# A change to a kernel

A Trainium2 kernel in Tile. Each change is traced through the code before it is run; then its result is given, and at the end why.

## The inputs

From the reference program:

~~~python
D_MODEL = 1024
BATCH = 1
SEQ = 256
DEPTH = 2
HEAD_DIM = 64
MIX_WIDTH = D_MODEL
FOX_HEADS = MIX_WIDTH // (4 * HEAD_DIM)
MOBA_HEADS = MIX_WIDTH // (4 * HEAD_DIM)
RWKV_HEADS = MIX_WIDTH // (2 * HEAD_DIM)
FOX_WIDTH = FOX_HEADS * HEAD_DIM
MOBA_WIDTH = MOBA_HEADS * HEAD_DIM
RWKV_WIDTH = RWKV_HEADS * HEAD_DIM
RWKV_DECAY_LORA = 64
RWKV_ICLR_LORA = 64
RWKV_GATE_LORA = 160
RWKV_GN_EPS = 64e-5
FOX_IN = 3 * FOX_WIDTH + FOX_HEADS
MOBA_IN = 3 * MOBA_WIDTH
RWKV_IN = 3 * RWKV_WIDTH + RWKV_DECAY_LORA + RWKV_ICLR_LORA + RWKV_GATE_LORA
IN_WIDTH = FOX_IN + MOBA_IN + RWKV_IN
FOX_QBLOCK = 128
MOBA_BLOCK = 256
MOBA_TOPK = 3
MOBA_QCHUNK = 32
ROPE_THETA = 500000.0
ROPE_DIM = HEAD_DIM // 4
FFN_DIM = 2816
MEM_LEN = 256
XATTN_HEADS = 4
XATTN_HEAD_DIM = 128
XATTN_WIDTH = XATTN_HEADS * XATTN_HEAD_DIM
NORM_EPS = 1e-6
DEPTH_2 = 1
CTX_LEN = 256
GRID_W = 64
ATTN_HEADS = 8
ATTN_KV_HEADS = 2
ATTN_GROUP = ATTN_HEADS // ATTN_KV_HEADS
HEAD_DIM_2 = 128
GDN_DK = 128
def setup_inputs(seed=0):
    out = dict(first_inputs(seed))
    for name, value in second_inputs(seed + 1).items():
        if name != "x":
            out[name + "_2"] = value
    return out
def setup_inputs(seed=0):
    import zlib
    import numpy as np
    out = dict(_drawn_inputs(seed))
    spreads = {}
    factors = {'ffn1_norm': 3.985,
     'fox_q_gain': 8.0,
     'fox_k_gain': 8.0,
     'moba_q_gain': 8.0,
     'moba_k_gain': 8.0,
     'rwkv_k_k': 6.419,
     'rwkv_ln_w': 5.803,
     'rwkv_ln_b': 4.765,
     'xattn_norm': 8.0,
     'xattn_mem_norm': 8.0,
     'xattn_q_gain': 8.0,
     'xattn_k_gain': 8.0,
     'ffn2_norm': 4.916,
     'ctx_2': 38.347,
     'c_ctx_2': 20.232,
     'b_mod_2': 14.194,
     'q_norm_w_2': 64.0,
     'k_norm_w_2': 64.0,
     'a_log_2': 10.749,
     'gdn_norm_w_2': 64.0,
     'ffn_conv_b_2': 64.0,
     'dt_bias_2': 3.998,
     'w_pa_2': 4.898,
     'w_up_2': 4.197,
     'ffn_conv_w_2': 4.157,
     'w_down_2': 4.152}
    for name, (base, spread) in spreads.items():
        noise = np.random.default_rng([zlib.crc32(name.encode()), seed]).standard_normal(out[name].shape)
        drawn = base * np.exp(spread * noise) if base else spread * noise
        out[name] = jnp.asarray(drawn.astype(out[name].dtype))
    for name, factor in factors.items():
        out[name] = (out[name] * factor).astype(out[name].dtype)
    return out
~~~

## The kernel

This version passes the check below. Parts that the changes do not touch are left out, as marked.

~~~python
import heapq
import math
from contextlib import ExitStack, nullcontext
import numpy as np
import concourse.bass as bass
import concourse.tile as tile
from concourse import mybir
F32 = mybir.dt.float32
F32R = mybir.dt.float32r
I32 = mybir.dt.int32
U8 = mybir.dt.uint8
AF = mybir.ActivationFunctionType
OP = mybir.AluOpType
AX = mybir.AxisListType
PSUM = bass.MemoryType.PSUM
# ... lines 16 to 24 left out
def _consts():
# ... lines 26 to 55 left out
    u = np.concatenate(lo + [m.T for m in lo] + [strict, incl, strict, incl], 1).astype(np.float32)
# ... lines 57 to 66 left out
def _cols(v):
    return np.asarray(v).reshape(-1, 128).T
# ... lines 69 to 86 left out
def _host(inp):
    a = {}
    fc, _, uc = _consts()
    a["fconst"], a["uconst"], a["axial"] = fc, uc, _axial()
# ... lines 91 to 146 left out
    a["pos"] = np.ascontiguousarray(np.asarray(inp["positions"][0], np.int32).reshape(2, 128).T)
# ... lines 148 to 162 left out
def f2(ap):
    return ap.rearrange("p a b -> p (a b)")
def v4(ps):
    return ps.rearrange("p (a b) -> p a b", a=4)
def v2(ps):
    return ps.rearrange("p (a b) -> p a b", a=2)
def merge(*chains, flags=None):
    flags = set() if flags is None else flags
    now, parked = 0.0, []
    heap = [(c[0], i, c[1]) for i, c in enumerate(chains)]
# ... lines 173 to 217 left out
    def bank(s):
        s.i += 1
        return s.b.bank(s.banks[s.i % len(s.banks)])
    def on(s, banks):
        return Env(s.b, s.pool, banks, s.sfx)
class Builder:
    def __init__(s, tc, ctx, d):
        s.tc, s.nc, s.ctx, s.d = tc, tc.nc, ctx, d
        s.base = ctx.enter_context(tc.tile_pool(name="base", bufs=1))
        s.stage = ctx.enter_context(tc.tile_pool(name="stage", bufs=1))
        s.ps = ctx.enter_context(tc.tile_pool(name="ps", bufs=1, space=PSUM))
        s.sm = ctx.enter_context(tc.tile_pool(name="sm", bufs=1))
        fc, s.coff, uc = _consts()
# ... lines 231 to 234 left out
        s.uc = s.base.tile([128, uc.shape[1]], U8, name="uconst")
# ... lines 236 to 238 left out
        xin = v2(d["x"])
        for hf in range(2):
# ... lines 241 to 245 left out
    def late_consts(s, pool):
        s.nc.sync.dma_start(s.fc[:, 128:], s.d["fconst"][:, 128:])
        s.nc.sync.dma_start(s.prm[:, 8:], s.d["prm"][:, 8:])
        n = s.uc.shape[1]
# ... lines 250 to 254 left out
        s.nc.vector.tensor_copy(s.uc, r[:, :n])
# ... lines 256 to 261 left out
    def act(s, out, in_, func=CP, scale=1.0, bias=0.0, accum=None):
        kw = {} if accum is None else dict(accum_out=accum)
        if func == CP and not isinstance(bias, float):
            func = AF.Identity
        return s.nc.scalar.activation(out, in_, func, scale=scale, bias=bias, **kw)
# ... lines 267 to 283 left out
    def mm(s, out, lhsT, rhs, start=True, stop=True):
        s.last_mm = s.nc.tensor.matmul(out, lhsT, rhs, start=start, stop=stop).ins
    def tr(s, out, in_):
        s.nc.tensor.transpose(out, in_, s.c("ident"))
    def bank(s, i):
        return s.ps.tile([128, 512], F32, name=f"b{i}", bufs=1)
# ... lines 290 to 323 left out
    def gemm_tok(s, w, kts, X, order=None, tail=False, at=None):
        xh, xl = X
        yield from s.turn()
        ps = [s.acc() for _ in range(2)]
        order = order or list(range(kts))
        held = []
        for i in range(0, kts, 2):
# ... lines 331 to 339 left out
            for tb in range(2):
                tk = slice(tb * 128, tb * 128 + 128)
                for i0, kk, (h, l) in held:
                    for j, k in enumerate(kk):
# ... lines 344 to 362 left out
    def gemm_pair(s, w, i, j, X, mid=None):
        yield from s.turn()
        ps = v2(s.acc())
# ... lines 366 to 398 left out
        for hf in range(2):
            s.squares(x, ss, hf)
        return s.root(e, ss, n)
    def part(s, e, x, X, g, kk):
        pt = v2(e.bank())
# ... lines 404 to 416 left out
    def mod_half(s, e, hf, sc):
# ... lines 418 to 421 left out
        for kk in range(2 * hf, 2 * hf + 2):
            pt = v2(e.bank())
# ... lines 424 to 434 left out
        ps = e.bank()
# ... lines 436 to 470 left out
    def scaled_t(s, e, x, dr, kk):
        pt = v2(e.bank())
# ... lines 473 to 488 left out
    def to_chan(s, e, X, src):
        h, l = X
        for k0 in range(0, h.shape[1], 2):
# ... lines 492 to 496 left out
            s.split(f2(h[:, k0:k0 + 2]), f2(l[:, k0:k0 + 2]), pt)
# ... lines 498 to 500 left out
    def ffn(s, wi, wo, g=None):
        x, X = s.x, s.X
        s.banks = (0, 1, 2)
        with s.tc.tile_pool(name="ffn", bufs=1) as pool:
# ... lines 505 to 507 left out
            def swiglu(ps, j):
# ... lines 509 to 513 left out
                s.split(G[0][:, j], G[1][:, j], sg)
            def start():
                s.rows(e, R)
                s.ts(r4, s.nr, 0.25)
                swiglu(first, 0)
            for j0 in (0, 11):
                G = (e.t([128, 11, 256], "gh", F32R), e.t([128, 11, 256], "gl", F32R))
                for j in range(11):
# ... lines 522 to 524 left out
                    else:
                        first = ps
                for hf in range(2):
                    s.hold = j0 > 0
                    at = (4, lambda: s.mod_half(e, 0, 1) if g is None else s.first_half(e, g)) if j0 and hf else None
                    ps = yield from s.gemm_tok(wo[hf][:, j0 * 512:(j0 + 11) * 512], 11, G, at=at)
# ... lines 531 to 548 left out
    def inverse(s, e, N, W, lows, pace=(1.0, 1.0)):
        nc = s.nc
        hs = [slice(0, 4), slice(4, 8)]
        c32 = e.t([128, 8, 32], "iv_c")
        for hf, sl in enumerate(hs):
            src = N[:, sl]
            if not lows[hf]:
                ps = e.bank()
                for j in range(4):
                    s.tr(ps[:, j * 128:j * 128 + 128], N[:, 4 * hf + j])
                src = v4(ps)
            for q in range(4):
                r = slice(32 * q, 32 * q + 32)
                s.act(c32[r, sl], src[r, :, r])
        NC = e.t([128, 8, 16], "iv_n")
        s.stt(NC, c32[:, :, :16], s.c("m01")[:, 0:1], s.c("e16")[:, None, :].to_broadcast([128, 8, 16]), OP.mult, OP.add)
        s.stt(NC, c32[:, :, 16:], s.c("m01")[:, 1:2], NC, OP.mult, OP.add)
        yield 2.5
        AR = e.t([128, 16, 8, 16], "iv_tz")
        nc.vector.memset(AR[:, 15, :, 15], 1.0)
        for j in range(15):
            nc.vector.stream_shuffle(AR[:, j, :, j:], NC[:, :, j:], [j] * 16 + [16 + j] * 16)
        yield 3.0 * pace[0]
        X = e.t([128, 16, 8], "iv_x")
        P = e.t([128, 16, 8], "iv_p")
        s.act(X, s.c("e16")[:, :, None].to_broadcast([128, 16, 8]))
        for i in range(1, 16):
            s.mul(P[:, :i + 1], AR[:, :i + 1, :, i], X[:, :i + 1])
            s.red(X[:, i], P[:, :i + 1].rearrange("p j u -> p u j"))
            if i % 2 == 0:
                yield 1.2 * pace[0]
        TZ = e.t([128, 16, 128], "iv_tz")
        T, Z = TZ[:, :8], TZ[:, 8:]
        for hf, sl in enumerate(hs):
            a, b = (W, T) if lows[hf] else (T, W)
            s.mul(a[:, sl].rearrange("p u (b i) -> p u b i", b=8),
                  X[:, :, sl].rearrange("p i u -> p u i")[:, :, None, :].to_broadcast([128, 4, 8, 16]),
                  s.c("bm")[:, None, :, None].to_broadcast([128, 4, 8, 16]))
            nc.vector.transpose(b[:, sl], a[:, sl])
        yield 3.0 * pace[0]
        odd = lambda ap, hf: ap.rearrange("p (b k i) -> p b k i", k=2, i=16)[:, :, 0 if lows[hf] else 1]
        for hf, sl in enumerate(hs):
            ps = e.bank()
            for j in range(4):
                s.mm(ps[:, j * 64:j * 64 + 64].rearrange("p (b i) -> p b i", i=16), N[:, 4 * hf + j], odd(T[:, 4 * hf + j], hf))
            s.act(Z[:, sl, :64], v4(ps[:, :256]))
        yield 1.5 * pace[1]
        for hf, sl in enumerate(hs):
            m = 0 if lows[hf] else 256
            ps = e.bank()
            for j in range(4):
                s.mm(ps[:, j * 64:j * 64 + 64], W[:, 4 * hf + j], Z[:, 4 * hf + j, :64])
            tv = T[:, sl].rearrange("p u (b k i) -> p u b k i", k=2, i=16)[:, :, :, 0 if lows[hf] else 1]
            nc.vector.copy_predicated(tv, odd(s.uc[:, m:m + 128], hf)[:, None].to_broadcast([128, 4, 4, 16]),
                                      ps[:, :256].rearrange("p (u b i) -> p u b i", u=4, i=16))
        yield 1.5 * pace[1]
        for hf, sl in enumerate(hs):
            nc.vector.transpose(W[:, sl], T[:, sl])
# ... lines 607 to 647 stand in the diff
        pf = s.base.tile([128, 2], F32, name="pos_f")
        s.nc.vector.tensor_copy(pf, s.pi)
        s.rope = s.base.tile([128, 2, 2, 8], F32, name="rope")
        ang, n = e.m([128, 2, 8], "rp_a"), e.m([128, 2, 8], "rp_n")
        for tb in range(2):
            s.ts(ang[:, tb], s.c("invf"), pf[:, tb:tb + 1])
        hi = float(np.float32(6.28125))
        mid = float(np.float32(np.round((TWO_PI - hi) * 2.0 ** 19) / 2.0 ** 19))
        lo = float(np.float32(TWO_PI - hi - mid))
        magic = 12582912.0
        for j, ph in enumerate((0.25, 0.0)):
            o = s.rope[:, j]
            s.ts(n, ang, 1.0 / TWO_PI, ph, OP.mult, OP.add)
            s.ts(n, n, magic, op0=OP.add)
            s.ts(n, n, -magic, op0=OP.add)
            s.stt(o, n, -hi, ang, OP.mult, OP.add)
            s.stt(o, n, -mid, o, OP.mult, OP.add)
            s.stt(o, n, -lo, o, OP.mult, OP.add)
            if ph:
                s.ts(o, o, math.pi / 2, op0=OP.add)
            s.ts(o, o, math.pi, -math.pi, OP.min, OP.max)
            s.act(o, o, AF.Sin)
    def mixer(s, l):
        x, d = s.x, s.d
        with s.tc.tile_pool(name="mix", bufs=1) as pool:
            s.banks = (0, 1)
            e = Env(s, pool, (2, 3), "r")
            m = {"X": s.X, "flags": set(), "R": e.t([128, 256], "R")}
            omu = e.t([128, 15], "omu")
            s.ts(omu, s.p(f"mu_{l}"), -1.0, 1.0, OP.mult, OP.add)
            m["omu"] = omu
            m["a0h"] = e.t([128, 4], "a0h")
            s.ts(m["a0h"], s.p(f"a0_{l}"), 0.5)
            yield from s.lora_gemm(e, l, m)
            flags = m["flags"]
            chains = [(0.0, s.rwkv(e, Env(s, pool, (4, 5), "q"), l, 0, m)),
                      (START[0], s.foxmoba(Env(s, pool, (6, 7), "x"), l, m)),
                      (START[1], s.rwkv(e, Env(s, pool, (4, 5), "p"), l, 1, m)),
                      (START[1], s.mix_out(l, m))]
            yield from merge(*chains, flags=flags)
    def mix_out(s, l, m):
        d, x, flags = s.d, s.x, m["flags"]
        for f in ("z1", "fmgemm", "inv1"):
            yield f
        ps = None
        for i, (f, k0) in enumerate((("y0", 0), ("y2", 2), ("y6", 6), ("y4", 4))):
            yield f
            ps = ps or [[s.bank(2 * hf + tb) for tb in range(2)] for hf in range(2)]
            xh, xl = m["Y"]
            for hf in range(2):
                h, w = s.piece(d[f"mo_{l}"][hf][:, k0 * 512:k0 * 512 + 1024], 1024)
                for tb in range(2):
                    tk = slice(tb * 128, tb * 128 + 128)
# ... lines 701 to 720 left out
        ps = s.bank(5)
# ... lines 722 to 729 left out
        ps = s.scale(p2, m)
# ... lines 731 to 739 left out
    def foxmoba(s, e, l, m):
# ... lines 741 to 743 left out
        ps = yield from s.gemm_tok(d[f"mia_{l}"][2], 8, X)
        after = s.last_mm
# ... lines 746 to 752 left out
        s.add(u, v2(pf[:, :8]), s.p(f"fb_{l}")[:, None, :].to_broadcast([128, 2, 4]))
        s.ts(u, u, -1.0)
        lf = e.t([128, 2, 4], "flf")
        s.softplus(e, f2(lf), f2(u), 8)
# ... lines 757 to 761 left out
        for i in range(2):
# ... lines 763 to 768 left out
            s.act(f2(pos[:, 2 * i:2 * i + 2]), pc)
        mask = s.c("causal")[:, None, 128:].to_broadcast([128, 4, 128])
        s.add(pos[:, :, 128:], pos[:, :, 128:], mask)
        for a in range(2):
# ... lines 773 to 776 left out
                s.act(q[:, tb], ps[tb], scale=s.nr[:, tb:tb + 1])
                sq = s.sm.tile([128, 512], F32, name="sq", bufs=1)
                s.act(sq, q[:, tb], AF.Square)
                s.red(ssq[:, tb], sq.rearrange("p (h e) -> p h e", h=8))
            if a == 1:
                flags.add("fmgemm")
            yield 1.0
            sf = f2(ssq)
            s.ts(sf, sf, 1.0 / 64, EPS, OP.mult, OP.add)
            r = v2(s.rsqrt(e, sf, 16))
            rq = e.t([128, 2, 4], "rq")
            s.ts(rq, r[:, :, :4], 0.125)
            yield 3.0
            for tb in range(2):
                k3 = q[:, tb, 256:].rearrange("p (h e) -> p h e", h=4)
                s.mul(k3, k3, r[:, tb, 4:, None].to_broadcast([128, 4, 64]))
                if a == 1:
                    for w in range(2):
                        z4 = q[:, tb, w * 256:w * 256 + 256].rearrange("p (h e) -> p h e", h=4)
                        s.mul(z4, z4, mg[:, None, w * 64:w * 64 + 64].to_broadcast([128, 4, 64]))
                    z = q[:, tb].rearrange("p (h e) -> p h e", h=8)
                    cs = s.rope[:, 0, tb, None, :].to_broadcast([128, 8, 8])
                    sn = s.rope[:, 1, tb, None, :].to_broadcast([128, 8, 8])
                    w = e.t([128, 4, 8, 8], "rot")
                    s.mul(w[:, 0], z[:, :, 0:8], cs)
                    s.mul(w[:, 1], z[:, :, 8:16], sn)
                    s.mul(w[:, 2], z[:, :, 8:16], cs)
                    s.mul(w[:, 3], z[:, :, 0:8], sn)
                    s.sub(z[:, :, 0:8], w[:, 0], w[:, 1])
                    s.add(z[:, :, 8:16], w[:, 2], w[:, 3])
            yield 2.0 + 4.0 * a
            qT = e.t([128, 4, 256], "qkT")
            for i in range(2):
                pt = e.bank()
                for j in range(2):
                    for tb in range(2):
                        s.tr(pt[:, j * 256 + tb * 128:j * 256 + tb * 128 + 128],
                             q[:, tb, (2 * i + j) * 128:(2 * i + j) * 128 + 128])
                o = f2(qT[:, 2 * i:2 * i + 2])
                if a == 0:
                    s.act(o, pt, scale=s.p(f"f{'qk'[i]}_{l}"))
                else:
                    s.act(o, pt)
            yield 2.0
            if a == 0:
                O = e.t([128, 2, 256], "fmo")
            else:
                yield "z1"
                if "Y" not in m:
                    m["Y"] = s.X
                s.split(m["Y"][0][:, 0:2], m["Y"][1][:, 0:2], O)
                flags.add("y0")
# ... lines 829 to 841 stand in the diff
                            b = s.c("causal")[:, 256 - n:]
                        s.stt(sc[:, h], o, rq[:, qb, h:h + 1], b, OP.mult, OP.add)
                if a == 0 and qb == 0:
                    s.add(sc, sc, mask)
                return sc
            def softmax(sc):
                mx = e.m([128, 4], "sm_mx")
                s.red(mx, sc, OP.max)
                s.ts(mx, mx, -1.0)
                su = e.m([128, 4], "sm_su")
                for h in range(4):
                    s.act(sc[:, h], sc[:, h], AF.Exp, bias=mx[:, h:h + 1], accum=su[:, h:h + 1])
                s.nc.vector.reciprocal(su, su)
                for h in range(4):
                    s.act(sc[:, h], sc[:, h], scale=su[:, h:h + 1])
            def values(qb, sc):
                PT = e.t([128, 2, 4, 128], "PT")
                for kb in range(qb + 1):
                    pt = e.bank()
                    for h in range(4):
                        s.tr(pt[:, h * 128:h * 128 + 128], sc[:, h, kb * 128:kb * 128 + 128])
                    s.act(f2(PT[:, kb]), pt)
# ... lines 864 to 874 stand in the diff
                    s.act(O[:, :, tk], v2(po[:, :256]))
                else:
                    s.split(m["Y"][0][:, 6:8, tk], m["Y"][1][:, 6:8, tk], v2(po[:, :256]))
                yield 2.0
            for qbs in ((0,), (1,)) if a == 0 else ((0, 1),):
                sc = [scores(qb) for qb in qbs]
                for t in sc:
                    yield 3.0
                    softmax(t)
                yield 5.0
                for qb, t in zip(qbs, sc):
                    yield from values(qb, t)
        flags.add("y6")
    def rwkv(s, e, ec, l, gi, m):
        d, nc, X, flags = s.d, s.nc, m["X"], m["flags"]
        gc = slice(gi * 256, gi * 256 + 256)
        ci = lambda nm, ct: s.p(f"{nm}_{l}")[:, 2 * gi + ct:2 * gi + ct + 1]
        t = ec.t
        def pair(i):
            return s.gemm_pair(d[f"mib_{l}"], i + 2 * gi, i + 2 * gi + 1, X)
        def zgemm(nm, i, nb, ps=None):
            ps = ps or (yield from pair(i))
            s.scale(ps, m)
            z = t([128, 2, 256], "rz" + nm, bufs=nb)
            for ct in range(2):
                s.shift(z[:, ct], ps[:, ct], l, m, i + 2 * gi + ct)
            return z
        if gi:
            yield "k0"
        pk = yield from pair(4)
        w2 = t([65, 256], "w2")
        nc.sync.dma_start(w2, d[f"w2_{l}"][:, gc])
        a2 = t([128, 256], "a2")
        nc.sync.dma_start(a2[64:128], d[f"a2_{l}"][:, gc])
        a = t([128, 2, 256], "ra", bufs=2)
        E = t([128, 2, 2, 256], "rE", bufs=2)
        E2 = t([128, 2, 256], "rE2", bufs=2)
        dS = t([128, 2], "rdS", bufs=2)
        ps = v2(ec.bank())
        for tb in range(2):
            s.mm(ps[:, tb], m["th"][:, tb * 128:tb * 128 + 128], w2)
        sig = t([128, 2, 256], "rkx")
        s.sigmoid(sig, ps)
        ps = v2(ec.bank())
        for ct in range(2):
            s.mm(ps[:, ct], a2[64:128, ct * 128:ct * 128 + 128], m["zw"][64:128])
        for ct in range(2):
            s.sigmoid(a[:, ct], ps[:, ct], m["a0h"][:, 2 * gi + ct:2 * gi + ct + 1])
        yield 1.0
        zk = yield from zgemm("k", 4, 2, pk)
        for ct in range(2):
            ps = ec.bank()
            for c in range(2):
                s.mm(ps[:, c * 256:c * 256 + 256], sig[:, c, ct * 128:ct * 128 + 128], s.c("tri"))
            p4 = ps.rearrange("p (c k t) -> p c k t", c=2, k=2)
            for k, (sl, sg) in enumerate(((0, 1.0), (1, 1.0), (1, -1.0))):
                s.act(v2(E[:, k, ct] if k < 2 else E2[:, ct]), p4[:, :, sl], AF.Exp, scale=sg)
            s.act(dS[:, ct:ct + 1], p4[:, 1, 0, 0:1], AF.Exp, scale=-1.0)
        kx = t([128, 2, 256], "rkx")
        for ct in range(2):
            s.ts(kx[:, ct], zk[:, ct], ci("kk", ct))
        sq = t([128, 2, 256], "rsq", bufs=2)
        s.act(sq, kx, AF.Square)
        n = s.head_sums(ec, sq, None)
        s.ts(n, n, 1e-24, op0=OP.max)
        yield 3.0
        n = s.rsqrt(ec, n, 8)
        yield 3.0
        ps = s.spread(ec, n)
        s.mul(kx, kx, v2(ps))
        km = t([128, 2, 256], "rsq", bufs=2)
        oka = t([128, 2], "oka")
        s.ts(oka, s.p(f"ka_{l}")[:, 2 * gi:2 * gi + 2], -1.0, 1.0, OP.mult, OP.add)
        for ct in range(2):
            s.act(km[:, ct], a[:, ct], scale=ci("ka", ct), bias=oka[:, ct:ct + 1])
        s.mul(dS, dS, E[:, 1, :, 127])
        s.stt(a, a, -1.0, kx)
        s.mul(a, a, E2)
        s.mul(E[:, 0], E[:, 0], kx)
        s.mul(zk, zk, km)
        flags.add(f"k{gi}")
        yield 3.0
        nb, kt = a, zk
        st = {}
        def inv():
            if gi:
# ... lines 961 to 974 stand in the diff
            yield from s.inverse(e, N, st["W"], (True, True))
            flags.add(f"inv{gi}")
        def rest():
            zr = yield from zgemm("r", 0, 1)
            zv = yield from zgemm("v", 8, 2)
            flags.add(f"z{gi}")
            rkw = t([128, 2, 2], "rkw")
            s.mul(rkw, s.c("ind2")[:, None, :].to_broadcast([128, 2, 2]),
                  s.p(f"rk_{l}")[:, 2 * gi:2 * gi + 2, None].to_broadcast([128, 2, 2]))
            rk = t([128, 2, 256], "rsq", bufs=2)
            s.mul(rk, zr, zk)
            bn = s.head_sums(ec, rk, rkw)
            s.mul(zk, zk, E2)
            s.mul(E[:, 1], E[:, 1], zr)
            vt = t([128, 2, 256], "rvt", bufs=2)
            ps = ec.bank()
            for c in range(2):
                for ct in range(2):
                    s.tr(ps[:, (c * 2 + ct) * 128:(c * 2 + ct) * 128 + 128], zv[:, ct, c * 128:c * 128 + 128])
            s.act(vt, v2(ps))
            yield 3.0
            ps = s.spread(ec, bn)
            s.mul(zv, zv, v2(ps))
            yield 2.0
            st["G"] = []
            for c in range(2):
                if gi:
                    yield f"scan0{c}"
# ... lines 1003 to 1015 stand in the diff
            bk = t([128, 2, 256], "rbk")
            ps = ec.bank()
            for j, src in enumerate((nb, kt)):
                for ct in range(2):
                    s.tr(ps[:, (j * 2 + ct) * 128:(j * 2 + ct) * 128 + 128], src[:, ct, :128])
            s.act(bk, v2(ps))
            st.update(vt=vt, bv=zv, bk=bk)
            yield 1.0
        yield from merge((0.0, inv()), (0.5, rest()), flags=flags)
        if gi:
            yield "scan0"
        W, bk, bv, vt = st["W"], st["bk"], st["bv"], st["vt"]
        g2 = t([128, 256], "g2")
        nc.sync.dma_start(g2, d[f"g2_{l}"][0:128, gc])
        g2b = t([32, 256], "g2b")
        nc.sync.dma_start(g2b, d[f"g2_{l}"][128:160, gc])
        y = t([128, 2, 256], "rzr" if gi else "ry")
        SB = t([128, 2, 128], "rSB")
        for c in range(2):
            cc = slice(c * 128, c * 128 + 128)
            G = st["G"][c]
            Wu = lambda h: W[:, 4 * (h % 2) + c * 2 + h // 2]
            ps = ec.bank()
            if c:
                for ct in range(2):
                    s.mm(ps[:, ct * 128:ct * 128 + 128], E[:, 0, ct, cc], SB[:, ct], ct == 0, False)
            for h in range(4):
                hc = slice(h * 64, h * 64 + 64)
                s.mm(ps[:, hc], G[:, h, 1], vt[:, c, hc], h == 0 and not c, h == 3)
            xx = t([128, 256], "rX")
            s.act(xx, ps[:, :256])
            yield 2.0
            ps = ec.bank()
            for h in range(4):
                hc = slice(h * 64, h * 64 + 64)
                s.mm(ps[:, hc], Wu(h), xx[:, hc])
            U = t([128, 256], "rU")
            s.act(U, ps[:, :256])
            yield 2.0
            if c == 0:
                ps = ec.bank()
                for ct in range(2):
                    o = ps[:, ct * 128:ct * 128 + 128]
                    pc = slice(ct * 128, ct * 128 + 128)
                    s.mm(o, bk[:, 0, pc], U[:, pc], True, False)
                    s.mm(o, bk[:, 1, pc], vt[:, 0, pc], False, True)
                for ct in range(2):
                    s.stt(SB[:, ct], ps[:, ct * 128:ct * 128 + 128], dS[:, ct:ct + 1], s.c("bd"))
                yield 1.0
            ps = ec.bank()
            for ct in range(2):
# ... lines 1067 to 1078 stand in the diff
        flags.add(f"scan{gi}")
        ps = ec.bank()
        s.mm(ps, s.c("bd"), f2(y))
        s.stt(f2(y), ps, -1.0 / 64, f2(y), OP.mult, OP.add)
        s.act(E2, y, AF.Square)
        n = s.head_sums(ec, E2, None)
        s.ts(n, n, 1.0 / 64, 64e-5, OP.mult, OP.add)
        yield 3.0
        n = s.rsqrt(ec, n, 8)
        yield 3.0
        ps = v2(s.spread(ec, n, nb.rearrange("p a (b c) -> p (a b) c", c=64)))
        for ct in range(2):
            s.stt(y[:, ct], y[:, ct], ci("lw", ct), ps[:, ct])
        for ct in range(2):
            s.stt(y[:, ct], y[:, ct], ci("lb", ct), bv[:, ct], OP.add, OP.add)
        ps = v2(ec.bank())
        for ct in range(2):
            s.mm(ps[:, ct], g2[:, ct * 128:ct * 128 + 128], m["zg"], True, False)
            s.mm(ps[:, ct], g2b[:, ct * 128:ct * 128 + 128], m["gs"], False, True)
        s.mul(y, y, ps)
        yield "z1"
        yield "fmgemm"
        if "Y" not in m:
            m["Y"] = s.X
        k0 = 2 + 2 * gi
        s.split(m["Y"][0][:, k0:k0 + 2], m["Y"][1][:, k0:k0 + 2], y)
        yield 3.0
        flags.add(f"y{k0}")
    def head_sums(s, e, sq, indw):
        ps = e.bank()
        for tb in range(2):
            for ct in range(2):
                o = ps[:, tb * 4 + ct * 2:tb * 4 + ct * 2 + 2]
                s.mm(o, sq[:, ct, tb * 128:tb * 128 + 128], s.c("ind2") if indw is None else indw[:, ct])
        n = e.m([128, 8], "hs", 2)
        s.nc.vector.tensor_copy(n, ps[:, :8])
        return n
    def spread(s, e, n, ne=None):
        if ne is None:
            ne = f2(e.t([128, 2, 256], "rsq", bufs=2)).rearrange("p (b c) -> p b c", c=64)
        s.nc.vector.tensor_copy(ne, n[:, :, None].to_broadcast([128, 8, 64]))
        nf = f2(ne)
        ps = e.bank()
        for ct in range(2):
            for tb in range(2):
                s.tr(ps[:, ct * 256 + tb * 128:ct * 256 + tb * 128 + 128], nf[:, tb * 256 + ct * 128:tb * 256 + ct * 128 + 128])
        return ps
    def mem_kv(s, e, l):
        d = s.d
        m = e.t([128, 2, D], "mem")
        s.nc.sync.dma_start(f2(m), d["mem"])
        X = (e.t([128, 8, 256], "sXh", F32R), e.t([128, 8, 256], "sXl", F32R))
        kT, v = e.t([128, 4, 256], "skT"), e.t([128, 2, 512], "sv")
# ... lines 1132 to 1136 left out
        for hf in range(2):
            s.squares(m, ss, hf)
        s.root(e, ss, 2, rm)
        ps = yield from s.gemm_tok(d[f"xkv_{l}"][0], 8, X)
        k = e.t([128, 2, 512], "mk")
        ssq = e.m([128, 2, 4], "mssq")
        for tb in range(2):
# ... lines 1144 to 1146 left out
            s.red(ssq[:, tb], v4(sq))
        yield 2.0
        sf = f2(ssq)
        s.ts(sf, sf, 1.0 / 128, EPS, OP.mult, OP.add)
        r = v2(s.rsqrt(e, sf, 8))
        for tb in range(2):
            k3 = v4(k[:, tb])
            s.mul(k3, k3, r[:, tb, :, None].to_broadcast([128, 4, 128]))
        yield 5.0
        for a in range(2):
# ... lines 1157 to 1161 left out
            s.act(f2(kT[:, 2 * a:2 * a + 2]), pt, scale=s.p(f"xk_{l}"))
        ps = yield from s.gemm_tok(d[f"xkv_{l}"][1], 8, X)
# ... lines 1164 to 1176 left out
    def xattn(s, l, g):
        x, d = s.x, s.d
        kT, v = s.kv
        with s.tc.tile_pool(name="xa", bufs=1) as pool:
# ... lines 1181 to 1185 left out
            for tb in range(2):
# ... lines 1187 to 1189 left out
                s.red(ssq[:, tb], v4(sq))
            yield 12.0
            qT = e.t([128, 4, 256], "xqT")
            for a in range(2):
# ... lines 1194 to 1198 left out
                s.act(f2(qT[:, 2 * a:2 * a + 2]), pt, scale=s.p(f"xq_{l}"))
            sf = f2(ssq)
# ... lines 1201 to 1206 left out
            for i in range(2):
                for qb in range(2):
                    ps = v2(e.bank())
                    P = e.t([128, 2, 256], "xP", bufs=3)
                    for j in range(2):
                        s.mm(ps[:, j], qT[:, 2 * i + j, qb * 128:qb * 128 + 128], kT[:, 2 * i + j])
                    s.attend(e, ps, P, rq[:, qb * 4 + 2 * i:qb * 4 + 2 * i + 2], 2)
                    yield 2.0
                    pt = e.bank()
                    for j in range(2):
                        for kb in range(2):
                            s.tr(pt[:, (j * 2 + kb) * 128:(j * 2 + kb) * 128 + 128], P[:, j, kb * 128:kb * 128 + 128])
                    s.act(PT[:, 2 * i:2 * i + 2, :, qb * 128:qb * 128 + 128], pt.rearrange("p (a b c) -> p a b c", a=2, b=2))
            O = tuple(t[:, 4:] for t in s.X)
            for i in range(2):
                po = e.bank()
                for j in range(2):
                    h = 2 * i + j
                    for kb in range(2):
                        s.mm(po[:, j * 256:j * 256 + 256], v[:, kb, h * 128:h * 128 + 128], PT[:, h, kb], kb == 0, kb == 1)
                s.split(f2(O[0][:, 2 * i:2 * i + 2]), f2(O[1][:, 2 * i:2 * i + 2]), po)
# ... lines 1228 to 1235 left out
    def modulation(s, e, lo, hi, dt):
# ... lines 1237 to 1257 left out
        ahead = [load(*left.pop(0)) for _ in range(WM - 1)]
# ... lines 1259 to 1282 left out
    def gdn_gates(s, e, X):
        d = s.d
        g = {}
        ps = s.acc()
# ... lines 1287 to 1293 left out
        p3 = v2(pt[:, :64])
# ... lines 1295 to 1302 left out
        s.softplus(e, f2(la), f2(u), 32)
# ... lines 1304 to 1334 left out
    def gdn_group(s, e, ec, X, hp, latent, S, o, flags, spare):
        d, g, t = s.d, s.g, ec.t
        cw = s.p("cw").rearrange("p (t j) -> p t j", j=3)
        H = slice(2 * hp, 2 * hp + 2)
# ... lines 1339 to 1341 left out
        def conv(i, nm, bufs):
# ... lines 1343 to 1349 left out
            h = v2(ec.bank())
# ... lines 1351 to 1359 left out
        ps = ec.bank()
# ... lines 1361 to 1371 left out
        r = v2(s.rsqrt(ec, f2(ss), 4))
        kt = t([128, 2, 2, 128], "gkt", bufs=2)
        for tb in range(2):
            for h in range(2):
                s.act(kt[:, tb, h], p4[:, tb, h], scale=r[:, tb, h:h + 1])
        yield 3.0
        ps = ec.bank()
        for h in range(2):
            for tb in range(2):
                s.tr(ps[:, h * 256 + tb * 128:h * 256 + tb * 128 + 128], kt[:, tb, h])
        k = t([128, 2, 256], "gk", bufs=2)
        s.act(f2(k), ps)
        flags.add(f"k{hp}")
        yield 1.0
        def inv():
# ... lines 1387 to 1394 left out
            s.mul(KK.rearrange("p a b c -> p (a b) c"), v4(ps), s.c("noti")[:, None, :].to_broadcast([128, 4, 128]))
            odd = latent and hp % 2
            DT = spare[0]() if odd else t([128, 8, 128], "gDT")
            N = t([128, 8, 128], "gN")
            for dr in range(2):
# ... lines 1400 to 1410 left out
                for st in range(2):
                    for h in range(2):
                        u = dr * 4 + st * 2 + h
                        s.stt(N[:, u], KK[:, ch(dr, st), h], g["nbe"][:, st, dr, 2 * hp + h:2 * hp + h + 1], DT[:, u])
                yield 2.0
            W = spare[1]() if odd else t([128, 8, 128], "gW", bufs=1 if latent else 2)
            a.update(W=W, DT=DT)
            yield from s.inverse(e, N, W, (True, False), (1.0, 1.0) if latent else PACE)
            flags.add(f"inv{hp}")
        def rest():
            cv = yield from conv(16 + 2 * hp, "gcv", 2)
            ps = ec.bank()
# ... lines 1423 to 1426 left out
            a["vt"] = vt = t([128, 2, 2, 128], "gvt", bufs=2)
            s.act(fl(vt), ps, scale=0.5)
# ... lines 1429 to 1433 left out
            ps = ec.bank()
# ... lines 1435 to 1441 left out
            r = s.rsqrt(ec, nn, 4)
            rq = t([128, 2, 2], "grq", bufs=2)
            s.ts(f2(rq), r, 128.0 ** -0.5)
# ... lines 1445 to 1449 left out
            ps = ec.bank()
            for c in range(2):
                for h in range(2):
                    cc = slice(c * 128, c * 128 + 128)
                    s.mm(ps[:, (c * 2 + h) * 128:(c * 2 + h) * 128 + 128], k[:, h, cc], q[:, h, cc])
# ... lines 1455 to 1457 left out
        yield from merge((0.0, inv()), (0.5, rest()), flags=flags)
        W, DT, vt = a["W"], a["DT"], a["vt"]
        if latent:
            for dr in range(2):
                for st in range(2):
                    u = slice(dr * 4 + st * 2, dr * 4 + st * 2 + 2)
# ... lines 1464 to 1467 left out
        for st in range(2):
            first, last = (not latent) and st == 0, latent and st == 1
            uw = lambda dr, h: dr * 4 + st * 2 + h
            units = [(dr, h, dr * 2 + h) for dr in range(2) for h in range(2)]
            if not first:
                R = t([128, 2, 2, 128], "gR")
                ps = ec.bank()
# ... lines 1475 to 1477 left out
                for dr, h, j in units:
                    s.stt(R[:, dr, h], ps[:, j * 128:j * 128 + 128], g["neg"][:, st, dr, 2 * hp + h:2 * hp + h + 1],
                          vt[:, ch(dr, st), h], OP.mult, OP.add)
                yield 2.5
            dl = t([128, 4, 128], "gdl")
            ps = ec.bank()
            for dr, h, j in units:
                s.mm(ps[:, j * 128:j * 128 + 128], W[:, uw(dr, h)], vt[:, ch(dr, st), h] if first else R[:, dr, h])
            for dr in range(2):
                for h in range(2):
                    s.act(dl[:, 2 * dr + h], v4(ps)[:, 2 * dr + h], scale=g["be"][:, st, dr, 2 * hp + h:2 * hp + h + 1])
            if latent:
                QD = t([128, 2, 2, 128], "gQD")
                ps = ec.bank()
# ... lines 1492 to 1497 left out
            if not last:
                kd = t([128, 2, 2, 128], "gkd2")
                for dr in range(2):
                    s.mul(kd[:, dr], kt[:, ch(dr, st)], g["kd"][:, st, dr, H, None].to_broadcast([128, 2, 128]))
            yield 2.5
            if latent:
                ps = ec.bank()
                for dr, h, j in units:
                    oo = ps[:, j * 128:j * 128 + 128]
                    s.mm(oo, QD[:, dr, h], S[:, dr, 2 * hp + h], True, False)
                    s.mm(oo, DT[:, uw(dr, h)], dl[:, j], False, True)
# ... lines 1509 to 1515 left out
            if not last:
                ps = ec.bank()
                for dr, h, j in units:
                    s.mm(ps[:, j * 128:j * 128 + 128], kd[:, dr, h], dl[:, j])
                if first:
# ... lines 1521 to 1527 left out
    def gdn(s, e, ec, X, latent, S, o=None, spare=None):
        yield from s.gdn_gates(e, X)
        flags = set()
        yield from merge(*[(hp * START[2 if latent else 4], s.gdn_group(e, ec, X, hp, latent, S, o, flags, spare)) for hp in range(4)],
                         flags=flags)
    def context(s, e):
        d = s.d
        cx = e.t([128, 2, D], "iv_tz")
        s.nc.sync.dma_start(f2(cx), d["ctx"])
# ... lines 1537 to 1540 left out
    def head_rms(s, e, t, n, nm):
# ... lines 1542 to 1548 left out
        sf = f2(ssq)
        s.ts(sf, sf, 1.0 / 128, EPS, OP.mult, OP.add)
        return s.rsqrt(e, sf, 2 * n)
    def attn_kv(s, e, X, kT, v, rot):
        d = s.d
        ps = yield from s.gemm_tok(d["wi_kv"][0], 8, X)
# ... lines 1555 to 1559 left out
        r = v2(s.head_rms(e, k, 2, "k"))
        yield 4.0
        for tb in range(2):
            k3 = v2(k[:, tb])
# ... lines 1564 to 1573 left out
        s.act(kT, v2(pt))
# ... lines 1575 to 1611 left out
    def attention(s, e, X, qcs, kcs, kT, v, q):
# ... lines 1613 to 1621 left out
        qT = e.t([128, 8, 256], "aqT")
        for hh in range(2):
            cs = slice(hh * 512, hh * 512 + 512)
            for tb in range(2):
                s.rotate(e, q[:, tb, cs], qcs[:, 0, tb], qcs[:, 1, tb], 4)
            for i in range(2 * hh, 2 * hh + 2):
# ... lines 1628 to 1631 left out
                s.act(f2(qT[:, 2 * i:2 * i + 2]), pt)
            yield 8.0
        OA = q.rearrange("p a (b c) -> p (a b) c", c=256)
        for h in range(8):
            PT = e.t([128, 4, 256], "aPT")
            for qb in range(2):
                ps = e.bank()
                for w in range(2):
                    s.mm(ps[:, w * 256:w * 256 + 256], qT[:, h, qb * 128:qb * 128 + 128], kT[w][:, h // 4])
                P = e.t([128, 1, 512], "aP", bufs=2)
                s.attend(e, ps[:, None, :], P, rq[:, qb * 8 + h:qb * 8 + h + 1], 1)
                yield 3.5
                pt = e.bank()
                for kb in range(4):
                    s.tr(pt[:, kb * 128:kb * 128 + 128], P[:, 0, kb * 128:kb * 128 + 128])
                s.act(PT[:, :, qb * 128:qb * 128 + 128], v4(pt))
            po = e.bank()
            for kb in range(4):
                s.mm(po[:, :256], v[kb // 2][:, kb % 2, (h // 4) * 128:(h // 4) * 128 + 128], PT[:, kb], kb == 0, kb == 3)
            s.act(OA[:, h], po[:, :256])
# ... lines 1652 to 1659 left out
        s.ga = [e.t([128, 4, 256], "aPT").rearrange("p (t a) b -> p t (a b)", t=2),
                [e.t([128, 1, 512], "aP", bufs=2)[:, 0] for _ in range(2)]]
# ... lines 1662 to 1666 left out
    def block2(s, out):
        d, nc, x = s.d, s.nc, s.x
        with s.tc.tile_pool(name="b2", bufs=1) as b2:
# ... lines 1670 to 1684 left out
            with s.tc.tile_pool(name="at", bufs=1) as pool:
# ... lines 1686 to 1695 left out
                for tb in range(2):
                    z3 = zg[:, tb].rearrange("p (h e) -> p h e", h=8)
                    s.mul(z3, z3, gn[:, None, :].to_broadcast([128, 8, 128]))
                    for h in range(8):
                        hc = slice(h * 128, h * 128 + 128)
                        s.stt(o[:, tb, hc], o[:, tb, hc], ro[:, tb * 8 + h:tb * 8 + h + 1], zg[:, tb, hc])
# ... lines 1702 to 1707 left out
                for hf in range(2):
                    hs = slice(hf * 512, hf * 512 + 512)
                    ps = yield from s.gemm_tok(d["wpa"][hf], 8, OA)
                    for tb in range(2):
                        s.mul(y[:, tb, hs], ps[tb], s.ga[hf][tb])
                OD = s.X
                yield from s.to_chan(e, OD, lambda tb: o[:, tb])
                for hf in range(2):
                    hs = slice(hf * 512, hf * 512 + 512)
                    ps = yield from s.gemm_tok(d["wpd"][hf], 8, OD)
                    for tb in range(2):
                        t = e.t([128, 512], "mt", bufs=2)
                        s.mul(t, ps[tb], gd[:, tb, hs])
                        s.add(y[:, tb, hs], y[:, tb, hs], t)
# ... lines 1722 to 1724 left out
                for hf in range(2):
                    hs = slice(hf * 512, hf * 512 + 512)
                    ps = yield from s.gemm_tok(d["wout"][hf], 8, YM, at=(4, lambda: s.mod_half(e, 0, 4)) if hf else None)
                    for tb in range(2):
                        t = e.t([128, 512], "mt", bufs=2)
                        s.mul(t, ps[tb], g1[:, hs])
                        s.add(x[:, tb, hs], x[:, tb, hs], t)
        with s.tc.tile_pool(name="cf", bufs=1) as pool:
# ... lines 1733 to 1735 left out
            G = (e.t([128, 22, 256], "gh", F32R), e.t([128, 22, 256], "gl", F32R))
            fw = s.p("fw").rearrange("p (t j) -> p t j", j=3)
            fb = s.p("fbias")
            for i in range(22):
# ... lines 1740 to 1748 left out
                s.split(G[0][:, i], G[1][:, i], y[:, 0])
# ... lines 1750 to 1753 left out
            for hf in range(2):
                hs = slice(hf * 512, hf * 512 + 512)
                ps = yield from s.gemm_tok(d["wdn"][hf], 22, G, tail=hf)
                for tb in range(2):
                    t = e.t([128, 512], "mt", bufs=2)
                    s.mul(t, ps[tb], g2[:, hs])
                    s.add(x[:, tb, hs], x[:, tb, hs], t)
                    s.mul(xf[:, tb, hs], x[:, tb, hs], fn[:, hs])
# ... lines 1762 to 1776 left out
def body(tc, d, out):
    with ExitStack() as ctx:
# ... lines 1779 to 1784 left out
        def keep():
            s.kv = (kvpool.tile([128, 4, 256], F32, name="kT"), kvpool.tile([128, 2, 512], F32, name="xv"))
            for a, b in zip(s.kv, s.skv):
# ... lines 1788 to 1845 left out
~~~

## The check

Each version is built for the chip and then run in the instruction-level simulator with its race detector on. The run must end, and the outputs must be finite and agree with the reference within bounds. A version can fail by a data race, a semaphore race, a deadlock, NaN or inf, wrong values, a read of memory that it has not written, or a refusal by the build. The simulator fills memory that was never written with NaN and refuses most reads of bytes that still belong to an earlier tile. Tile gives a tile its slot at its first write; tiles of one tag take their slots in the order in which the code first writes them, while other ready work may be reordered; a deadlock over slots is found when the kernel is built.

## Change 1, to the kernel above

~~~diff
--- before.py
+++ after.py
@@ -607,41 +607,63 @@
         yield 1.5 * pace[1]
         qd = lambda i: slice(32 * i, 32 * i + 32)
         eo = [(hf, (2 * b, 2 * b + 1) if lows[hf] else (2 * b + 1, 2 * b)) for hf in range(2) for b in range(2)]
-        for hf, (ee, oo) in eo:
-            ps = e.bank()
-            for j in range(4):
-                u = 4 * hf + j
-                s.mm(ps[qd(oo), j * 32:j * 32 + 32], N[qd(ee), u, qd(oo)], T[qd(ee), u, qd(ee)])
-            s.act(Z[qd(oo), hs[hf], :32], v4(ps[qd(oo), :128]))
+        alike = lows[0] == lows[1]
+        co = lambda hf, w: 4 * w * hf if alike else 0
+        ps = e.bank()
+        for j in range(4):
+            for hf, (ee, oo) in eo:
+                u, c = 4 * hf + j, co(hf, 32) + 32 * j
+                s.mm(ps[qd(oo), c:c + 32], N[qd(ee), u, qd(oo)], T[qd(ee), u, qd(ee)])
+        if alike:
+            for oo in sorted({oo for _, (_, oo) in eo}):
+                s.act(Z[qd(oo), :, :32], ps[qd(oo), :256].rearrange("p (a b) -> p a b", a=8))
+        else:
+            s.act(Z[:, :4, :32], v4(ps[:, :128]))
+        zu = lambda hf, j: 4 * hf + j if alike else j
         yield 1.5 * pace[1]
-        for hf, (ee, oo) in eo:
-            ps = e.bank()
-            own = (ee < 2) == lows[hf]
-            for j in range(4):
-                u = 4 * hf + j
-                s.mm(ps[qd(ee), j * 32:j * 32 + 32], Z[qd(oo), u, :32], W[qd(oo), u, qd(oo)])
-            if own:
-                for j in range(4):
-                    u = 4 * hf + j
-                    s.mm(ps[qd(oo), j * 32:j * 32 + 32], W[qd(oo), u, qd(oo)], Z[qd(oo), u, :32])
-                nc.vector.tensor_copy(T[qd(oo), hs[hf], qd(ee)], v4(ps[qd(oo), :128]))
-            s.act(W[qd(ee), hs[hf], qd(oo)], v4(ps[qd(ee), :128]))
+        own = [(hf, q) for hf, q in eo if (q[0] < 2) == lows[hf]]
+        ps = e.bank()
+        for j in range(4):
+            for hf, (ee, oo) in eo:
+                u, c = 4 * hf + j, co(hf, 32) + 32 * j
+                s.mm(ps[qd(ee), c:c + 32], Z[qd(oo), zu(hf, j), :32], W[qd(oo), u, qd(oo)])
+        for j in range(4):
+            for hf, (ee, oo) in own:
+                u, c = 4 * hf + j, 256 + co(hf, 32) + 32 * j
+                s.mm(ps[qd(oo), c:c + 32], W[qd(oo), u, qd(oo)], Z[qd(oo), zu(hf, j), :32])
+        if alike:
+            for hf, (ee, oo) in own[:1]:
+                nc.vector.tensor_copy(T[qd(oo), :, qd(ee)], ps[qd(oo), 256:].rearrange("p (a b) -> p a b", a=8))
+            for hf, (ee, oo) in eo[:2]:
+                s.act(W[qd(ee), :, qd(oo)], ps[qd(ee), :256].rearrange("p (a b) -> p a b", a=8))
+        else:
+            for hf, (ee, oo) in own:
+                nc.vector.tensor_copy(T[qd(oo), hs[hf], qd(ee)], v4(ps[qd(oo), 256:384]))
+            for hf, (ee, oo) in eo:
+                s.act(W[qd(ee), hs[hf], qd(oo)], v4(ps[qd(ee), :128]))
         yield 1.5 * pace[1]
-        for hf, sl in enumerate(hs):
-            a, b = (slice(0, 64), slice(64, 128)) if lows[hf] else (slice(64, 128), slice(0, 64))
-            ps = e.bank()
-            for j in range(4):
-                u = 4 * hf + j
-                s.mm(ps[b, j * 64:j * 64 + 64], N[a, u, b], T[a, u, a])
-            s.act(Z[b, sl, :64], v4(ps[b, :256]))
+        ab = [(slice(0, 64), slice(64, 128)) if low else (slice(64, 128), slice(0, 64)) for low in lows]
+        ps = e.bank()
+        for j in range(4):
+            for hf, (a, b) in enumerate(ab):
+                u, c = 4 * hf + j, co(hf, 64) + 64 * j
+                s.mm(ps[b, c:c + 64], N[a, u, b], T[a, u, a])
+        if alike:
+            s.act(Z[ab[0][1], :, :64], ps[ab[0][1]].rearrange("p (a b) -> p a b", a=8))
+        else:
+            s.act(Z[:, :4, :64], v4(ps[:, :256]))
         yield 1.5 * pace[1]
-        for hf, sl in enumerate(hs):
-            a, b = (slice(0, 64), slice(64, 128)) if lows[hf] else (slice(64, 128), slice(0, 64))
-            ps = e.bank()
-            for j in range(4):
-                u = 4 * hf + j
-                s.mm(ps[a, j * 64:j * 64 + 64], Z[b, u, :64], W[b, u, b])
-            s.act(W[a, sl, b], v4(ps[a, :256]))
+        ps = e.bank()
+        for j in range(4):
+            for hf, (a, b) in enumerate(ab):
+                u, c = 4 * hf + j, co(hf, 64) + 64 * j
+                s.mm(ps[a, c:c + 64], Z[b, zu(hf, j), :64], W[b, u, b])
+        if alike:
+            a, b = ab[0]
+            s.act(W[a, :, b], ps[a].rearrange("p (a b) -> p a b", a=8))
+        else:
+            for sl, (a, b) in zip(hs, ab):
+                s.act(W[a, sl, b], v4(ps[a, :256]))
         yield 1.5 * pace[1]
     def rope_tables(s):
         e = Env(s, s.sm, (7,), "")
@@ -829,13 +851,15 @@
             def scores(qb):
                 n = 128 * (qb + 1)
                 sc = e.t([128, 4, 256], "fcb" if a and qb else "sc")[:, :, :n]
+                pp = [e.bank() for _ in range(2)]
+                for i in range(2):
+                    for p in range(2):
+                        rw = slice(64 * p, 64 * p + 64)
+                        s.mm(pp[p][:, i * n:i * n + n], qT[rw, i, qb * 128:qb * 128 + 128], qT[rw, 2 + i, :n])
                 for p in range(2):
-                    ps = e.bank()
                     for i in range(2):
                         h = 2 * i + p
-                        o = ps[:, i * n:i * n + n]
-                        rw = slice(64 * p, 64 * p + 64)
-                        s.mm(o, qT[rw, i, qb * 128:qb * 128 + 128], qT[rw, 2 + i, :n])
+                        o = pp[p][:, i * n:i * n + n]
                         if a == 0:
                             b = pos[:, h, :n]
                         else:
@@ -864,11 +888,11 @@
                 yield 2.0
                 po = e.bank()
                 for i in range(2):
-                    for p in range(2):
-                        h = 2 * i + p
-                        vc = slice(a * 256 + h * 64, a * 256 + h * 64 + 64)
-                        o = po[64 * p:64 * p + 64, i * 128:i * 128 + 128]
-                        for kb in range(qb + 1):
+                    for kb in range(qb + 1):
+                        for p in range(2):
+                            h = 2 * i + p
+                            vc = slice(a * 256 + h * 64, a * 256 + h * 64 + 64)
+                            o = po[64 * p:64 * p + 64, i * 128:i * 128 + 128]
                             s.mm(o, v[:, kb, vc], PT[:, kb, h], kb == 0, kb == qb)
                 tk = slice(qb * 128, qb * 128 + 128)
                 if a == 0:
@@ -961,14 +985,15 @@
                 yield "inv0"
             N = t([128, 8, 128], "rN")
             nc.gpsimd.memset(N, 0.0)
-            for p in range(2):
-                ps = e.bank()
-                rw = slice(64 * p, 64 * p + 64)
-                for c in range(2):
-                    cc = slice(c * 128, c * 128 + 128)
-                    for ct in range(2):
-                        u = c * 2 + ct
-                        s.mm(ps[:, u * 128:u * 128 + 128], nb[rw, ct, cc], E[rw, 0, ct, cc])
+            pp = [e.bank() for _ in range(2)]
+            for c in range(2):
+                cc = slice(c * 128, c * 128 + 128)
+                for ct in range(2):
+                    u = c * 2 + ct
+                    for p in range(2):
+                        rw = slice(64 * p, 64 * p + 64)
+                        s.mm(pp[p][:, u * 128:u * 128 + 128], nb[rw, ct, cc], E[rw, 0, ct, cc])
+            for p, ps in enumerate(pp):
                 nc.vector.copy_predicated(N[:, 4 * p:4 * p + 4], s.uc[:, 512:640][:, None, :].to_broadcast([128, 4, 128]), v4(ps))
             yield 3.0
             st["W"] = t([128, 8, 128], "rW", bufs=2)
@@ -1003,13 +1028,15 @@
                 cc = slice(c * 128, c * 128 + 128)
                 G = t([128, 4, 3, 128], "rG", bufs=2)
                 nc.gpsimd.memset(G, 0.0)
-                for h in range(4):
-                    ct, rw = h // 2, slice(64 * (h % 2), 64 * (h % 2) + 64)
-                    ps = ec.bank()
-                    s.mm(ps[:, :128], nb[rw, ct, cc], E[rw, 1, ct, cc])
-                    s.mm(v2(ps[:, 128:384]), kt[rw, ct, cc], E[rw, 0:2, ct, cc])
-                    nc.vector.copy_predicated(f2(G[:, h]), s.uc[:, 640:1024], ps[:, :384])
-                    yield 1.5
+                for ct in range(2):
+                    pp = [(ec.bank(), slice(64 * p, 64 * p + 64)) for p in range(2)]
+                    for ps, rw in pp:
+                        s.mm(ps[:, :128], nb[rw, ct, cc], E[rw, 1, ct, cc])
+                    for ps, rw in pp:
+                        s.mm(v2(ps[:, 128:384]), kt[rw, ct, cc], E[rw, 0:2, ct, cc])
+                    for p, (ps, rw) in enumerate(pp):
+                        nc.vector.copy_predicated(f2(G[:, 2 * ct + p]), s.uc[:, 640:1024], ps[:, :384])
+                    yield 3.0
                 st["G"].append(G)
             if gi:
                 yield "scan0"
@@ -1067,12 +1094,11 @@
                 o = ps[:, ct * 128:ct * 128 + 128]
                 if c:
                     s.mm(o, SB[:, ct], E[:, 1, ct, cc], ct == 0, False)
-                for pr in range(2):
-                    h = 2 * ct + pr
-                    hc = slice(h * 64, h * 64 + 64)
-                    oo = o[64 * pr:64 * pr + 64]
-                    s.mm(oo, U[:, hc], G[:, h, 0], ct == 0 and not c, False)
-                    s.mm(oo, vt[:, c, hc], G[:, h, 2], False, ct == 1)
+                for k, first in ((0, ct == 0 and not c), (2, False)):
+                    for pr in range(2):
+                        h = 2 * ct + pr
+                        hc = slice(h * 64, h * 64 + 64)
+                        s.mm(o[64 * pr:64 * pr + 64], vt[:, c, hc] if k else U[:, hc], G[:, h, k], first, k == 2 and ct == 1)
             s.act(y[:, :, cc], v2(ps[:, :256]))
             flags.add(f"scan{gi}{c}")
             yield 2.0
~~~

### Trace

1. The hunks, in order.
- Hunk 1, `inverse`: each of four stages now uses one `e.bank()`. The loops run `j` outer and `(hf, (ee, oo))` inner. New names include `alike`, `co`, `zu`, `ab`; `own` is now a list. It touches `Z`, `W`, `T` and PSUM columns.
- Hunk 2, `scores`: two banks `pp`, all four matmuls first, then the `stt` reads.
- Hunk 3, `values`: `kb` and `p` loops are swapped, one bank `po`.
- Hunk 4, `rwkv.inv`: two banks `pp`, matmuls interleaved over `rw`, then `copy_predicated` into `N`.
- Hunk 5, `rest`: two `ec` banks per `ct`, writes `G[:, 2*ct+p]`, one yield per pair.
- Hunk 6, scan output: `U` matmuls for both `pr`, then `vt` matmuls; the start and stop flags are rewritten.

2. Hunk 1, the calls. `rwkv` passes `lows=(True, True)`, so `alike` is true and `eo` = (0,(0,1)), (0,(2,3)), (1,(0,1)), (1,(2,3)). `gdn_group` passes `(True, False)`, so `alike` is false and `eo` = (0,(0,1)), (0,(2,3)), (1,(1,0)), (1,(3,2)). The default flags of `mm` are `start=True, stop=True`, so each matmul is its own group. Clearing bits leaves data in place, so packing finished results in one bank loses no values.

3. Stage one, data. For `alike`, `c = 128*hf + 32*j` spans columns 0 to 256 on quadrants 1 and 3. The `act` reads `ps[qd(oo), :256]` for oo in {1, 3} as 8 units of 32, and unit `4*hf+j` sits at `32*u`. Every byte read was written. For not alike, `c = 32*j`, hf 0 writes quadrants 1 and 3, and hf 1 writes quadrants 0 and 2. `ps[:, :128]` is fully written, and `Z[:, :4, :32]` holds both halves, read back through `zu = j` at `qd(oo)`. The indexing agrees.

4. Stage one, row tiles. The row tile follows the start partition of the operands, here `qd(ee)`, and the column tile follows the output `qd(oo)`. In the old code each bank received four matmuls with one `ee`, so one row tile wrote each bank. In the new code, trip j=0 of `alike` issues rows 0 to quadrant 1, rows 64 to quadrant 3, rows 0 to quadrant 1, rows 64 to quadrant 3, all into one `ps`. Not alike issues rows 0, 64, 32, 96 to quadrants 1, 3, 0, 2.
Do different row tiles write one bank with nothing between them? They do. The Trainium skill, "TensorE: Matmul & The Clock Gate", states that matmuls in distinct row groups run concurrently, starting a few nanoseconds apart, so program order of start and end does not keep them from overlapping. The Trainium skill, "PSUM — Partial Sum Buffer", gives the vendor rule that different row tiles may not access one bank at once, with software responsible for the separation. Its measured collision is narrower: same bank and same quadrant. In stage one each quadrant gets a single row tile, so only the bank-wide rule is broken here.

5. Stage two, data. `own` for `alike` is (0,(0,1)), (1,(0,1)). The second loop writes quadrant 1, columns `256 + 128*hf + 32*j`, with the last ending at 512. `T[qd(1), :, qd(0)]` reads `ps[qd(1), 256:]`, fully written. `W[qd(ee), :, qd(oo)]` for `eo[:2]` reads quadrants 0 and 2, columns 0 to 256, written by the first loop. For not alike, `own` is (0,(0,1)) and (1,(3,2)); they write quadrants 1 and 2 at columns 256 to 384, which matches `256:384`. The `W` blocks written are off-diagonal, and the matmuls read only `W[qd(oo), u, qd(oo)]`. No index is wrong.

6. Stage two, row tiles per quadrant. Both loops take operands from `qd(oo)`. For `alike`: row 1 writes quadrant 0, row 3 writes quadrant 2, then row 1 writes quadrant 1. No quadrant is shared.
For not alike, the first loop per `j` issues row 1 to quadrant 0, row 3 to quadrant 2, row 0 to quadrant 1, row 2 to quadrant 3. The second loop issues row 1 to quadrant 1 and row 2 to quadrant 2.
Quadrant 1 therefore receives row tile 0 at columns 96 to 128 (j=3), then, two matmuls later, row tile 1 at columns 256 to 288. Quadrant 2 receives row tile 3 and then row tile 2. All are 32×32 tiles with 32 fp32 columns each. The second loop reads only `W` and `Z`, which are ready before the first loop starts, so no wait lies between them. Tile gives two TensorE instructions queue order only, which does not cover different row tiles in one bank. In the old code the bank for (0,(0,1)) held only row tile 1, for both of its loops. This is the same-bank, same-quadrant case of step 4, and it occurs in every `gdn_group` call.

7. Stages three and four. For `alike`, one row tile (0 to 64, then 64 to 128) writes columns `256*hf + 64*j` up to 512, read as 8 units of 64. For not alike, rows 0 to 64 write partitions 64 to 128 and rows 64 to 128 write partitions 0 to 64 at columns 0 to 256. `Z[:, :4, :64]` and `zu` agree. Two row tiles alternate in one bank on disjoint quadrants, which again meets only the bank-wide rule.

8. Hunks 2, 4 and 5. Each row slice `rw` has its own bank `pp[p]`. `Env.bank` alternates over two banks with `bufs=1`, so the pair has two distinct tags. Both tiles are fully read before the next yield or `bank()` call, so no slot cycle forms. With n=256, columns end at 512. `G[:, 2*ct+p]` uses `rw` of `p`, equal to the old `h % 2`. These three hunks close.

9. Hunk 3. For qb=1, i=0: start on partitions 0 to 64, start on 64 to 128, then both accumulate. A start clears only the quadrants it writes, so the two groups are independent. The i=1 starts come after both i=0 groups finish. Operands span all 128 rows, so only column tiles differ.

10. Hunk 6. For c=0, ct=0: both `U` matmuls start, each on its own half, then the `vt` matmuls accumulate. For ct=1, columns 128 to 256 have clear bits, so `U` overwrites and `vt` adds. For c=1 the `SB` start at ct=0 covers all quadrants, and ct=1 overwrites and then accumulates. Stop falls on the last matmul of each half, `k == 2 and ct == 1`. The sums are unchanged.

11. Weighing. Indices, coverage and accumulation flags close in all six hunks. The open fault is the merging of row tiles into one bank in `inverse`. Under the bank-wide rule it is met first in stage one of the first `rwkv` call. Under the narrower bank and quadrant rule it is met in stage two with `lows=(True, False)`. How finely the check tracks this, and whether the build or the run reports it, the Trainium skill does not say. The forecast is a PSUM bank conflict between unsynchronised TensorE writes.

Verdict before the run: it fails with a data race (chance of passing: 20 in 100).

### Result

The version failed with a data race.

~~~text
PsumBankConflict: PSUM bank conflict (core 0): PE WRITE(b6_7065) and the earlier PE WRITE(b6_7065) both use PSUM bank 5, partitions 32-63, and nothing orders them: the earlier instruction is PE instruction #3853 and engine PE is only synchronized with PE instructions through #3814. PSUM collision: two Tensor Engine matmuls from different row tiles (stationary operands at SBUF partitions 0 and 32, tiling mode 32x32) write the same PSUM bank quadrant (partitions 32-63 and 32-63) without ordering. The PE array runs different row tiles of one tiling mode concurrently; on trn2 this is NRT error 1004 (PSUM_COLLISION) at 4 or more fp32 columns per matmul and silently wrong sums at 1-2 columns.
Prior Instruction I-7080 :  PE Matmult out=[dt.float32@b6_7065_set+16480:[[512, 32], [1, 32]]] in=[dt.float32@gW_6487_set+896:[[1024, 32], [1, 32]], dt.float32@iv_tz_6828_set+1408:[[2048, 32], [1, 32]]] start_tensor_calc=True stop_tensor_calc=True tile_size=(32, 32) tile_position=(0, 32) 
Current Instruction I-7082 :  PE Matmult out=[dt.float32@b6_7065_set+16640:[[512, 32], [1, 32]]] in=[dt.float32@iv_tz_6828_set+66560:[[2048, 32], [1, 32]], dt.float32@gW_6487_set+32800:[[1024, 32], [1, 32]]] start_tensor_calc=True stop_tensor_calc=True tile_size=(32, 32) tile_position=(32, 32) 
~~~

## Trying a fix

Step 6 found it. I-7080 is its row tile 0 at column 96 (16480 = 32·512 + 96), I-7082 its row tile 1 at column 256 (16640). The `own` products need another bank when `alike` is false, taken after `ps` has been read.

~~~diff
--- before.py
+++ after.py
@@ -628,8 +628,13 @@
                 u, c = 4 * hf + j, co(hf, 32) + 32 * j
                 s.mm(ps[qd(ee), c:c + 32], Z[qd(oo), zu(hf, j), :32], W[qd(oo), u, qd(oo)])
+        pw = ps
+        if not alike:
+            for hf, (ee, oo) in eo:
+                s.act(W[qd(ee), hs[hf], qd(oo)], v4(ps[qd(ee), :128]))
+            pw = e.bank()
         for j in range(4):
             for hf, (ee, oo) in own:
                 u, c = 4 * hf + j, 256 + co(hf, 32) + 32 * j
-                s.mm(ps[qd(oo), c:c + 32], W[qd(oo), u, qd(oo)], Z[qd(oo), zu(hf, j), :32])
+                s.mm(pw[qd(oo), c:c + 32], W[qd(oo), u, qd(oo)], Z[qd(oo), zu(hf, j), :32])
         if alike:
             for hf, (ee, oo) in own[:1]:
@@ -639,7 +644,5 @@
         else:
             for hf, (ee, oo) in own:
-                nc.vector.tensor_copy(T[qd(oo), hs[hf], qd(ee)], v4(ps[qd(oo), 256:384]))
-            for hf, (ee, oo) in eo:
-                s.act(W[qd(ee), hs[hf], qd(oo)], v4(ps[qd(ee), :128]))
+                nc.vector.tensor_copy(T[qd(oo), hs[hf], qd(ee)], v4(pw[qd(oo), 256:384]))
         yield 1.5 * pace[1]
         ab = [(slice(0, 64), slice(64, 128)) if low else (slice(64, 128), slice(0, 64)) for low in lows]
~~~

In `pw` quadrant 1 sees only row tile 1 and quadrant 2 only row tile 2; in `ps` each quadrant keeps one row tile. The `W` blocks written earlier are off-diagonal, so the later products still read unchanged diagonals. Reading `ps` before `pw` is taken avoids a slot cycle even over one bank tag. The other stages hold one row tile per quadrant. What remains is a fault that the stop hid, perhaps behind left-out lines. Chance of passing: 86 in 100.

The patched version passed the check.

The passing run confirms that giving the `own` products a separate bank removes the reported collision; the patched version was not run on a chip. The patch cures that fault. For `lows=(True, False)` it gives up the single bank of stage two and places the `W` copies before the `own` products in the code. Different row tiles still share a bank on separate quadrants: in stages one and two for both patterns of `lows`, in stages three and four for `lows=(True, False)`. That still breaks the vendor's bank-wide rule of step 4, and the passing check does not show it safe on a chip. No hunk was proven alone.

## Why change 1 failed

Two matmuls from different row tiles of one tiling mode may not write one bank quadrant with nothing ordering them, and disjoint columns do not separate them. The Trainium skill, "PSUM — Partial Sum Buffer", measured this on trn2: error 1004 at 4 or more fp32 columns. These matmuls write 32 columns, so by that measurement a chip would raise the error when the two overlap. Before the change, each `eo` entry took its own tile from `e.bank()`, and both of its loops read one `qd(oo)`.

The trace in hindsight. The trace's forecast of failure was right. Step 6 decided it, naming both clashing pairs before the run. Step 11's order, `rwkv` first, rests on lines of `body` that are left out.

The result settles step 11's doubt about the check: the run reports the conflict, by bank and quadrant. The sharing of a bank on separate quadrants, which steps 4 and 7 hold against the bank-wide rule, was not reported, in the patched version either. The quadrant 2 clash of step 6, row tile 3 and then row tile 2, goes with the same repair. Step 8's count of two banks holds for the callers in `mixer`, which gives each `Env` two.

To carry over. When small matmuls from several PSUM tiles are merged into one bank, list for each output quadrant the start partitions of the operands of every matmul writing it, for each argument pattern of the callers. Two different row tiles of one tiling mode on one quadrant of a bank, with nothing ordering them, can collide even at disjoint columns. The vendor's rule is wider: different row tiles may not access one bank at the same time, whatever the quadrants.
